# A change to a kernel

A Trainium2 kernel in raw Bass. Each change is traced through the code before it is run; then its result is given, and at the end why.

## The inputs

From the reference program:

~~~python
D_MODEL = 1024
BATCH = 1
SEQ = 512
DEPTH = 2
DEC_BATCH = 1
DEC_SEQ = 64
PAST_LEN = 128
CHUNK = 64
N_A = DEPTH // 2
N_B = DEPTH - N_A
MLP_CHUNK = 128
GMLP_GROUPS = 8
D_GATE = D_MODEL
GMLP_GC = D_GATE // GMLP_GROUPS
N_HEADS = 16
N_KV_HEADS = 4
HEAD_DIM = D_MODEL // N_HEADS
GQA_GROUP = N_HEADS // N_KV_HEADS
WINDOW = 128
WIN_CHUNKS = WINDOW // CHUNK
PEER_HEADS = 8
N_KEYS = 128
N_EXPERTS = N_KEYS * N_KEYS
PEER_TOPK = 16
D_KEY = 256
D_HALF = D_KEY // 2
PEER_BLOCK = 512
EPS = 1e-6
NEG = -1e30
kernel_name = "yoco_gmlp_swa_sink_alibi_peer_stream_step"
_drawn_inputs = setup_inputs
def setup_inputs(seed: int = 0) -> dict:
    key = jax.random.key(seed)
    ks = jax.random.split(key, 24)
    f32 = jnp.float32
    nrm = lambda k, shape, s: jax.random.normal(k, shape, f32) * s
    w_cache = min(WINDOW, PAST_LEN)
    return {
        'x_prompt': nrm(ks[0], (BATCH, SEQ, D_MODEL), 1.0),
        'x_sample': nrm(ks[1], (DEC_BATCH, DEC_SEQ, D_MODEL), 1.0),
        'cache_k_win': nrm(ks[2], (DEC_BATCH, w_cache, N_KV_HEADS, HEAD_DIM), 1.0),
        'cache_v_win': nrm(ks[3], (DEC_BATCH, w_cache, N_KV_HEADS, HEAD_DIM), 1.0),
        'norm_mix': 1.0 + nrm(ks[4], (DEPTH, D_MODEL), 0.05),
        'norm_ffn': 1.0 + nrm(ks[5], (DEPTH, D_MODEL), 0.05),
        'gmlp_w_in': nrm(ks[6], (N_A, D_MODEL, 2 * D_GATE), D_MODEL ** -0.5),
        'gmlp_norm_v': 1.0 + nrm(ks[7], (N_A, D_GATE), 0.05),
        'gmlp_w_s': nrm(ks[8], (N_A, GMLP_GROUPS, MLP_CHUNK, MLP_CHUNK), MLP_CHUNK ** -0.5),
        'gmlp_b_s': 1.0 + nrm(ks[9], (N_A, GMLP_GROUPS, MLP_CHUNK), 0.1),
        'gmlp_w_out': nrm(ks[10], (N_A, D_GATE, D_MODEL), D_GATE ** -0.5),
        'norm_kv': 1.0 + nrm(ks[11], (D_MODEL,), 0.05),
        'w_kv': nrm(ks[12], (D_MODEL, 2 * N_KV_HEADS * HEAD_DIM), D_MODEL ** -0.5),
        'attn_w_q': nrm(ks[13], (N_B, D_MODEL, N_HEADS * HEAD_DIM), D_MODEL ** -0.5),
        'attn_sinks': nrm(ks[14], (N_B, N_HEADS), 0.5),
        'attn_w_o': nrm(ks[15], (N_B, N_HEADS * HEAD_DIM, D_MODEL), (N_HEADS * HEAD_DIM) ** -0.5),
        'peer_w_q': nrm(ks[16], (DEPTH, D_MODEL, PEER_HEADS * D_KEY), D_MODEL ** -0.5),
        'peer_sub_keys': nrm(ks[17], (DEPTH, PEER_HEADS, 2, N_KEYS, D_HALF), D_HALF ** -0.5),
        'peer_u': nrm(ks[18], (DEPTH, N_EXPERTS, D_MODEL), D_MODEL ** -0.5),
        'peer_v': nrm(ks[19], (DEPTH, N_EXPERTS, D_MODEL), 0.25),
        'norm_final': 1.0 + nrm(ks[20], (D_MODEL,), 0.05),
    }
def setup_inputs(seed=0):
    import zlib
    import numpy as np
    out = dict(_drawn_inputs(seed))
    spreads = {}
    factors = {'attn_sinks': 3.252}
    for name, (base, spread) in spreads.items():
        noise = np.random.default_rng([zlib.crc32(name.encode()), seed]).standard_normal(out[name].shape)
        drawn = base * np.exp(spread * noise) if base else spread * noise
        out[name] = __import__('jax').numpy.asarray(drawn.astype(out[name].dtype))
    for name, factor in factors.items():
        out[name] = (out[name] * factor).astype(out[name].dtype)
    return out
~~~

## The kernel

This version passes the check below. Parts that the changes do not touch are left out, as marked.

~~~python
from contextlib import ExitStack
import numpy as np
import concourse.bass as bass
from concourse import mybir
F32, F32R, F16, U32 = mybir.dt.float32, mybir.dt.float32r, mybir.dt.float16, mybir.dt.uint32
ALU = mybir.AluOpType
ACT = mybir.ActivationFunctionType
AX = mybir.AxisListType.X
P = 128
D, SEQ, DEC = 1024, 512, 64
T = SEQ + DEC
DT = D // P
TCS = [128, 128, 128, 128, 64]
NTC = len(TCS)
GROUPS = 8
# ... lines 16 to 57 left out
LOADS = ["ing", "outg", "pq0g", "ind", "outd", "pq0d", "kvd", "kvg", "qg", "og", "pq1g", "qd", "od", "pq1d"]
SPLIT = [name for name in LOADS if name[-1] == "g"]
G_MIX0, G_V, G_FFN0, G_KV, G_MIX1, G_FFN1, G_FIN = range(7)
NORM = {k: i for i, k in enumerate(("n0g", "n0d", "n1g", "n2g", "n1d", "n2d", "n3d", "n3g", "n4g", "n4d", "n5d", "n5g"))}
# ... lines 62 to 64 left out
PARTS = {k: i for i, k in enumerate(("mix0", "out", "ffn0", "kv", "mix1", "ffn1"))}
def count(name):
    return TILES[name[:-1]][1]
def plan():
# ... lines 69 to 103 left out
    norm("n0g")
# ... lines 105 to 128 left out
def program(nc, xT, ckT, cv, gains, lin, uvd, uvg0, uvg1, skT, wsT, bs, sinks, dist, ident_c, iota_a, scaled_c, rank_c,
# ... lines 130 to 134 left out
    with ExitStack() as ctx:
# ... lines 136 to 181 left out
        at = [0]
# ... lines 183 to 194 left out
        ws = at_("ws", 54272, [P, GROUPS, P], F32)
# ... lines 196 to 231 left out
        lo_done = [sem(f"lo_done{s}") for s in range(4)]
        consts_in, sample_in, attn_in, sk_in, icn_in = (sem(n) for n in (
            "consts_in", "sample_in", "attn_in", "sk_in", "icn_in"))
        x_in, xd_in, iota_in = [sem(f"x_in{dt}") for dt in range(DT)], sem("xd_in"), sem("iota_in")
        ones_done, ws_masked = sem("ones_done"), sem("ws_masked")
# ... lines 237 to 301 left out
        def wait_slot(eng, name, m):
            if m >= 4:
                last, k = name, m - 4
            elif name == "ing":
# ... lines 306 to 309 left out
            if last[-1] == "g":
                eng.wait_ge(lo_done[m % 4], LO[last] + k // 4 + 1)
# ... lines 312 to 316 left out
        def high(eng, copy, name, m):
            s = m % 4
            eng.wait_ge(raw_in[s], 16 * (KB[name] + m // 4 + 1))
            if m >= 4:
                eng.wait_ge(*tile_done(name, m - 4))
            elif name == "kvg":
                eng.wait_ge(sums_done, NPAIR)
            elif name != "ing":
                last = SPLIT[SPLIT.index(name) - 1]
                eng.wait_ge(*tile_done(last, count(last) - 4 + m))
            copy(wh[:, s, :], raw[:, s, :]).then_inc(hi_done[s], 1)
# ... lines 328 to 336 left out
        def _(sp):
            def linear(name, tiles=None):
                t0 = TILES[name[:-1]][0]
                for m in tiles or range(count(name)):
# ... lines 341 to 378 left out
            linear("ing", range(4))
            load_x("d")
            linear("ing", range(4, 16))
# ... lines 382 to 393 left out
        def _(pe):
            def tile_g(name, m, part=None):
                s = m % 4
                out = bank[s][:, 0:TG_]
                pe.wait_ge(lo_done[s], LO[name] + m // 4 + 1)
# ... lines 399 to 437 left out
            def gmlp(grp):
                for m in range(2 * DT):
                    tile(f"in{grp}", m, "mix0", xd, (nv_done, DT * APPLY["mix0d"]))
# ... lines 441 to 467 left out
                pe.wait_ge(ws_masked, 1)
                for q in range(GROUPS):
                    b = 4 + q % 4
                    pe.wait_ge(free[b], BASE[f"mix{grp}"][b] + q // 4)
                    for n, c in enumerate(CHUNKS[grp]):
                        mm = pe.matmul(bank[b][:, span(grp, c)], vn[grp][0:TCS[c], n, P * q:P * q + P],
                                       ws[0:TCS[c], q, 0:TCS[c]], start=(n == 0), stop=True, skip_group_check=True)
# ... lines 475 to 654 left out
            norm_sums("n0g")
# ... lines 656 to 758 left out
        def _(act):
# ... lines 760 to 768 left out
            def weight_high(name, m):
                high(act, lambda out, in_: act.activation(out, in_, ACT.Copy), name, m)
            def ahead(name, m):
                if m + 4 < count(name):
                    weight_high(name, m + 4)
                    return
                k = SPLIT.index(name) + 1
                if name != "pq0g" and k < len(SPLIT):
                    weight_high(SPLIT[k], m + 4 - count(name))
# ... lines 778 to 882 left out
                    for m in range(HP - 3, HP):
                        weights_at(l, f"top{m}")
            def weights_at(l, place):
                for s in early(l, place):
                    weight(l, s)
            def gates_high(l, c):
                b = 4 + c % 2
                act.wait_ge(full[b], BASE[f"gt{l}"][b] + 1)
                act.activation(gh[:, TCO[c]:TCO[c] + TCS[c]], bank[b][:, 0:TCS[c]], ACT.Copy,
                               scale=GS).then_inc(gh_done, 1)
            def gate_exp(l, n):
                c = ORDER[n]
                act.wait_ge(sub_done, NTC * l + n + 1)
                act.activation(ex[0:TCS[c]], ex[0:TCS[c]], ACT.Exp).then_inc(exp_done, 1)
            def to_w(l, m):
                b, c = 2 + m % 2, m // (TD // TB)
                act.wait_ge(full[b], BASE[f"bld{l}"][b] + m // 2 + 1)
                if m == 0:
                    act.wait_ge(h_out, 16 * (l + 1))
                if c >= 1:
                    act.wait_ge(a_done, NPAIR * l + m - PER + 1)
                act.activation(gate_block(c, m % PER), bank[b][:, :].rearrange("p (t j e) -> p j e t", t=TB, e=2),
                               ACT.Copy, scale=1.0 / GS).then_inc(free[b], 1)
            def gelu(l, i):
                act.wait_ge(full[i % 2], BASE[f"peer{l}"][i % 2] + i // 2 + 1)
                if i >= RING:
                    act.wait_ge(a_done, NPAIR * l + i - RING + 1)
                act.activation(scored(i), bank[i % 2][:, :], ACT.Gelu_apprx_tanh).then_inc(free[i % 2], 1)
            def weight(l, s):
                k = s % 8
                act.wait_ge(dot_done, NSTEP * l + s + 1)
                act.activation(act8[:, k:k + 1], dot[:, k:k + 1], ACT.Gelu_apprx_tanh).then_inc(act_done, 1)
                act.wait_ge(act_done, NSTEP * l + s + 1)
                act.activation(wgt[:, k:k + 1], act8[:, k:k + 1], ACT.Copy, scale=gateg[:, s:s + 1])\
                    .then_inc(wgt_done, 1)
            def experts(l):
                n = 0
                for i in range(2 if l else 3, NTC):
                    for k in range(FIRST[l][i]):
                        gelu(l, n + k)
                    n += FIRST[l][i]
                    gate_exp(l, i)
                    gelu(l, n)
                    weights_at(l, f"sel{i}")
                    n += 1
                for c in DC:
                    gates_high(l, c)
                for i in range(n, RING0 - 1):
                    gelu(l, i)
                n = max(n, RING0 - 1)
                weights_at(l, "hot0")
                for m in range(1, LEAD):
                    weights_at(l, f"hot{m}")
                    to_w(l, m - 1)
                    if m % 2 == 1 and n + m // 2 < RING - 1:
                        gelu(l, n + m // 2)
                for i in range(NPAIR):
                    todo = steps(l, i)
                    if i == NPAIR - 1:
                        act.wait_ge(full[7], BASE[f"peer{l}"][7] + 1)
                        for dt in range(DT):
                            act.wait_ge(dsum_done, DT * l + dt + 1)
                            square(f"n{3 + 2 * l}d", h[:, dt, COLS["d"]], dt)
                    for s in todo[:HEAD]:
                        weight(l, s)
                    if i + LEAD - 1 < NBLD:
                        to_w(l, i + LEAD - 1)
                    if i <= NPAIR - RING:
                        gelu(l, i + RING - 1)
                    for s in todo[HEAD:]:
                        weight(l, s)
            act.dma_start(ident[:, :], ident_c).then_inc(consts_in, 16)
            act.dma_start(gain[:, :, :], gains).then_inc(consts_in, 16)
            for dt in range(DT):
                act.wait_ge(x_in[dt], 16)
                square("n0g", h[:, dt, COLS["g"]], dt)
            root("n0g")
            act.dma_start(iotaA[:, :, :], iota_a).then_inc(iota_in, 16)
            act.dma_start(ws[:, :, :], wsT).then_inc(sample_in, 16)
            act.dma_start(bsb[:, :, :], bs.broadcast_to([P, GROUPS, P])).then_inc(sample_in, 16)
# ... lines 963 to 968 stand in the diff
            selection(0, "d", 2)
            experts(0)
            def squares_of_sums(l):
                root(f"n{3 + 2 * l}d")
                for dt in range(DT):
                    act.wait_ge(hsum_done, DT * l + dt + 1)
                    square(f"n{3 + 2 * l}g", h[:, dt, COLS["g"]], dt)
                root(f"n{3 + 2 * l}g")
            squares_of_sums(0)
            act.dma_start(ck[:, :, :], ckT).then_inc(attn_in, 16)
            act.dma_start(cvs[:, :], cv).then_inc(attn_in, 16)
            act.dma_start(dst[:, :], dist).then_inc(attn_in, 16)
            act.dma_start(snk[:, :], sinks.broadcast_to([P, HEADS])).then_inc(attn_in, 16)
            high_parts("kv", "kvg")
            for m in range(4):
                act.wait_ge(*tile_done("kvd", m))
                act.activation(kvs[:, m, COLS["d"]], bank[m][:, 0:TD], ACT.Copy).then_inc(free[m], 1)
                weight_high("kvg", m)
            for m in range(4):
                act.wait_ge(*tile_done("kvg", m))
                act.activation(kvs[:, m, COLS["g"]], bank[m][:, 0:TG_], ACT.Copy).then_inc(free[m], 1)
                ahead("kvg", m)
            high_parts("mix1", "mix1g")
            def queries(grp):
                for m in range(DT):
                    act.wait_ge(*tile_done(f"q{grp}", m))
                    act.activation(qT[grp][:, m, :], bank[m % 4][:, 0:SIZE[grp]], ACT.Copy,
                                   scale=DH ** -0.5).then_inc(free[m % 4], 1)
                    if grp == "g":
                        ahead("qg", m)
                    elif m == 4:
                        gate_exp(1, 0)
            queries("g")
            for b in range(4):
                act.wait_ge(free[b], BASE["kvg"][b] + 1)
            act.dma_start(kvT, kvs[:, :, SEQ - P:SEQ]).then_inc(out_done, 16)
            act.dma_start(kwin[:, :, DEC:P], kvs[:, 0:2, SEQ:T]).then_inc(out_done, 16)
            act.wait_ge(vnat_done, 3)
            act.dma_start(vwin[DEC:P, :], vnat[0:DEC, 4, :]).then_inc(out_done, 16)
            act.wait_ge(attn_in, 16 * 4)
            def att_exp(grp, n):
                j, c = UNITS[grp][n]
                w, wk, S, u = TCS[c], sum(keys(c)[1]), S_[grp], UNIT0[grp] + n
                for e in range(2):
                    hd = 4 * (2 * (j // 4) + e) + j % 4
                    act.wait_ge(nm_done, 2 * u + e + 1)
                    act.activation(S[0:w, n % SS, e, 0:wk], S[0:w, n % SS, e, 0:wk], ACT.Exp,
                                   bias=nm[0:w, n % SS, e, :], accum_out=den[0:w, n % SS, e, :]).then_inc(p_done, 1)
                    act.activation(es[0:w, n % SS, e, :], snk[0:w, hd:hd + 1], ACT.Exp,
                                   bias=nm[0:w, n % SS, e, :]).then_inc(es_done, 1)
            def att_copy(grp, n):
                j, c = UNITS[grp][n]
                w, wks, pT = TCS[c], keys(c)[1], pT_[grp]
                base = BASE[f"att{grp}"]
                act.wait_ge(full[2 + n % 2], base[2 + n % 2] + n // 2 + 1)
                if n >= 2:
                    act.wait_ge(full[4 + n % 2], base[4 + n % 2] + n // 2)
                if wks == [P, P]:
                    act.activation(pT[:, n % 2, :, :], bank[2 + n % 2][:, :].rearrange("p (a q) -> p a q", a=4),
                                   ACT.Copy).then_inc(free[2 + n % 2], 1)
                    return
                src = bank[2 + n % 2][:, :].rearrange("p (e m q) -> p e m q", e=2, m=2)
                dstp = pT[:, n % 2, :, :].rearrange("p (e m) q -> p e m q", e=2)
                for m, wk in enumerate(wks):
                    a = act.activation(dstp[0:wk, :, m, 0:w], src[0:wk, :, m, 0:w], ACT.Copy)
                a.then_inc(free[2 + n % 2], 1)
            def att_evac(grp, n):
                j, c = UNITS[grp][n]
                b = 4 + n % 2
                act.wait_ge(full[b], BASE[f"att{grp}"][b] + n // 2 + 1)
                if grp == "g":
                    act.activation(xh[:, j, span(grp, c)], bank[b][:, 0:TCS[c]], ACT.Copy).then_inc(oh_done, 1)
                else:
                    act.activation(xd[:, j, span(grp, c)], bank[b][:, 0:TCS[c]], ACT.Copy).then_inc(free[b], 1)
            def attention(grp):
                for n in range(len(UNITS[grp]) + 3):
                    if n < len(UNITS[grp]):
                        att_exp(grp, n)
                    if 0 <= n - 2 < len(UNITS[grp]):
                        att_copy(grp, n - 2)
                    if 0 <= n - 3:
                        att_evac(grp, n - 3)
                    if grp == "d":
                        weights_at(1, f"att{n}")
            attention("g")
            squares_of_h("n4g", "og")
            high_parts("ffn1", "ffn1g")
            selection(1, "g")
            queries("d")
            attention("d")
            squares_of_h("n4d", "od")
            selection(1, "d", 1)
            experts(1)
            squares_of_sums(1)
        @block.gpsimd
        def _(pool):
            def low_parts(k):
                for dt in range(0, DT, 2):
                    low_part(pool, k, dt, xl_done)
            def indices(l, grp):
                pool.wait_ge(top_done, tops(l, grp) + HP)
                for i, c in enumerate(ORDER):
                    if c not in CHUNKS[grp]:
                        continue
                    n = TCS[c]
                    t = ti[0:n, c, :, :].rearrange("p (h two) k -> p h two k", two=2)
                    pool.tensor_copy(t1[0:n, c], t[:, :, 0, :].rearrange("p h k -> p k h"))
                    pool.tensor_copy(t2[0:n, c], t[:, :, 1, :].rearrange("p h k -> p k h"))
                    pool.tensor_copy(d1[0:n, c, 0, :], t[:, :, 0, 0]).then_inc(t1_done, 1)
                    pool.wait_ge(t1_done, NTC * l + i + 1)
                    pool.tensor_tensor(d1[0:n, c, 1:TOPK, :], t1[0:n, c, 1:TOPK, :], t1[0:n, c, 0:TOPK - 1, :],
                                       ALU.subtract).then_inc(d1_done, 1)
            def gather(l, s):
                if s >= SLOTS:
                    pool.wait_ge(ax_done, NSTEP * l + s - SLOTS + 1)
                pool.indirect_dma_start(row(l, s), None, uvg[l],
                                        bass.IndirectOffsetOnAxis(idxg[:, s:s + 1], 0)).then_inc(g_in[s % SLOTS], 16)
            def experts(l):
                indices(l, "g")
                pool.wait_ge(gsel_done, len(GC) * l + 1)
                for s in range(SLOTS):
                    gather(l, s)
                pool.memset(acc[:, :, :], 0.0).then_inc(acc_zero, 1)
                for s in range(SLOTS, NSTEP):
                    if s % P == 0:
                        pool.wait_ge(gsel_done, len(GC) * l + s // P + 1)
                    if s == BEFORE_TOP[l] + 2:
                        indices(l, "d")
# ... lines 1097 to 1109 stand in the diff
            def later_lows(name):
                for m in range(4, count(name)):
                    s = m % 4
# ... lines 1113 to 1120 stand in the diff
                pool.wait_ge(xh_done, DT + q + 1)
                pool.tensor_tensor(xl[:, q, :], vT["g"][:, q, :], xh[:, q, :].bitcast(F32), ALU.subtract)\
                    .then_inc(xl_done, 1)
            later_lows("outg")
            first_lows("pq0g")
            low_parts(PARTS["ffn0"])
            later_lows("pq0g")
            experts(0)
            low_parts(PARTS["kv"])
            first_lows("kvg")
            first_lows("qg")
            low_parts(PARTS["mix1"])
            later_lows("qg")
            first_lows("og")
            for n, (j, c) in enumerate(UNITS["g"]):
                w, wk, S = TCS[c], sum(keys(c)[1]), S_["g"]
                pool.wait_ge(rin_done, n + 1)
                for e in range(2):
                    pool.tensor_scalar(S[0:w, n % SS, e, 0:wk], S[0:w, n % SS, e, 0:wk], rin[0:w, n % SS, e, :], None,
                                       ALU.mult).then_inc(pn_done, 1)
            later_lows("og")
            first_lows("pq1g")
            low_parts(PARTS["ffn1"])
            later_lows("pq1g")
            experts(1)
        @block.vector
        def _(dve):
            def variance(name):
                b, cols, n = NBANK[name], COLS[name[-1]], SIZE[name[-1]]
                dve.wait_ge(full[b], BASE[name][b] + 1)
                dve.tensor_scalar(rstd[:, cols], bank[b][:, 0:n], 1.0 / D, EPS, ALU.mult, ALU.add).then_inc(var_done, 1)
            def inverse(name):
                k, b, cols = NORM[name], NBANK[name], COLS[name[-1]]
                dve.wait_ge(std_done, k + 1)
                dve.reciprocal(rstd[:, cols], rstd[:, cols]).then_inc(rstd_done, 1)
                dve.wait_ge(rstd_done, k + 1)
                dve.nop().then_inc(free[b], 1)
            def stats(name):
                variance(name)
                inverse(name)
            def apply(gi, grp, src, out, part=None, pieces=range(DT)):
                for dt in pieces:
                    dve.scalar_tensor_tensor(out=out(dt), in0=src(dt), scalar=gain[:, gi, dt:dt + 1],
                                             in1=rstd[:, COLS[grp]], op0=ALU.mult, op1=ALU.mult).then_inc(nv_done, 1)
                    if part is not None and dt >= 3 and dt % 2 == 1:
                        low_part(dve, PARTS[part], dt - 2, xo_done)
                if part is not None:
                    low_part(dve, PARTS[part], DT - 1, xo_done)
            def normed(norm, gi, grp, part=None):
                if norm is not None:
                    stats(norm)
                x = xf if grp == "g" else xd
                apply(gi, grp, lambda dt: h[:, dt, COLS[grp]], lambda dt: x[:, dt, :], part)
            def gmlp(grp):
                n, u, v = SIZE[grp], uT[grp], vT[grp]
                stats(f"n1{grp}")
                apply(G_V, grp, lambda dt: v[:, dt, :], lambda dt: v[:, dt, :])
                for k, c in enumerate(CHUNKS[grp]):
                    dve.wait_ge(full[5], BASE[f"vtr{grp}"][5] + k + 1)
                    dve.tensor_copy(vn[grp][0:TCS[c], k, 512:D], bank[5][0:TCS[c], :]).then_inc(free[5], 1)
                dve.wait_ge(free[4], BASE[f"vtr{grp}"][4] + len(CHUNKS[grp]))
                dve.wait_ge(free[5], BASE[f"vtr{grp}"][5] + len(CHUNKS[grp]))
                dve.nop().then_inc(vnat_done, 1)
                dve.wait_ge(sample_in, 32)
                if grp == "d":
                    steps_at(0, "mix")
                for q in range(GROUPS):
                    b = 4 + q % 4
                    dve.wait_ge(full[b], BASE[f"mix{grp}"][b] + q // 4 + 1)
                    ins = dve.tensor_tensor(v[:, q, 0:2 * P].rearrange("p (c n) -> p c n", c=2),
                                            bank[b][:, 0:2 * P].rearrange("p (c n) -> p c n", c=2),
                                            bsb[:, q, None, :].broadcast_to([P, 2, P]), ALU.add)
                    if grp == "g":
                        ins = dve.tensor_tensor(v[:, q, 2 * P:n], bank[b][:, 2 * P:n], bsb[:, q, 0:DEC], ALU.add)
                    ins.then_inc(free[b], 1)
                    dve.wait_ge(free[b], BASE[f"mix{grp}"][b] + q // 4 + 1)
                    dve.tensor_tensor(v[:, q, :], v[:, q, :], u[:, q, :], ALU.mult).then_inc(mixu_done, 1)
            def add_to_h(l, name):
                grp = name[-1]
                for m in range(DT):
# ... lines 1201 to 1350 left out
                ins.then_inc(b_one, 1)
            def gate_product(l, i):
                dve.wait_ge(free[i % 2], BASE[f"peer{l}"][i % 2] + i // 2 + 1)
                for b in (2, 3):
                    dve.wait_ge(free[b], BASE[f"bld{l}"][b] + TD // TB // 2 * (i // PER + 1))
                if i >= 2:
                    dve.wait_ge(sums_done, NPAIR * l + i - 1)
                dve.tensor_tensor(a[:, i % 2, :].rearrange("p (e j t) -> p e j t", e=2, t=TB),
                                  scored(i).rearrange("p (e j t) -> p e j t", e=2, t=TB),
                                  gate_block(i // PER + 1, i % PER).rearrange("p j e t -> p e j t"),
                                  ALU.mult).then_inc(a_done, 1)
            def dot_x(l, s):
                u = row(l, s)[:, 0:D]
                dve.wait_ge(*landed(l, s))
                dve.tensor_tensor_reduce(u, u, xrow[:, min(s // P, 2), :],
                                         1.0, 0.0, ALU.mult, ALU.add, dot[:, s % 8:s % 8 + 1]).then_inc(dot_done, 1)
            def axpy(l, s):
                n = min(s // P, 2)
                dve.wait_ge(wgt_done, NSTEP * l + s + 1)
                dve.wait_ge(ax_done, NSTEP * l + s)
                dve.scalar_tensor_tensor(out=acc[:, n, :], in0=row(l, s)[:, D:RD], scalar=wgt[:, s % 8:s % 8 + 1],
                                         in1=acc[:, n, :], op0=ALU.mult, op1=ALU.add).then_inc(ax_done, 1)
            def gathered(l, s):
                dot_x(l, s)
                if s == 0:
                    dve.wait_ge(acc_zero, l + 1)
                else:
                    axpy(l, s - 1)
            def experts(l):
                dve.wait_ge(iota_in, 16)
                for c in DC:
                    take(l, c)
                for m in range(LEAD):
                    one_hot(l, m)
                    steps_at(l, f"hot{m}")
                gate_product(l, 0)
                for i in range(NPAIR):
                    if i + LEAD < NBLD:
                        one_hot(l, i + LEAD)
                    todo = steps(l, i)
                    if i == NPAIR - 1:
                        dense_to_h(l)
                    head = HEAD if i < NPAIR - RING else 0
                    for s in todo[:head]:
                        gathered(l, s)
                    if i + 1 < NPAIR:
                        gate_product(l, i + 1)
                    for s in todo[head:]:
                        gathered(l, s)
                axpy(l, NSTEP - 1)
                gathered_to_h(l)
            def dense_to_h(l):
                dve.wait_ge(h_in, 16 * (l + 1))
                for dt in range(DT):
                    b = 4 + dt // 2
                    dve.wait_ge(full[b], BASE[f"peer{l}"][b] + 1)
                    dve.tensor_tensor(h[:, dt, 0:TD], hx[:, dt, 0:TD], bank[b][:, TD * (dt % 2):TD * (dt % 2) + TD],
                                      ALU.add).then_inc(dsum_done, 1)
                    if dt % 2 == 1:
                        dve.wait_ge(dsum_done, DT * l + dt + 1)
                        dve.nop().then_inc(free[b], 1)
            def gathered_to_h(l):
                norm = f"n{3 + 2 * l}d"
                variance(norm)
                for dt in range(DT):
                    b = dt % 3
                    dve.wait_ge(full[b], BASE[f"fin{l}"][b] + dt // 3 + 1)
                    dve.tensor_tensor(h[:, dt, TD:T], hx[:, dt, TD:T], bank[b][:, 0:T - TD], ALU.add).then_inc(free[b], 1)
                    dve.wait_ge(free[b], BASE[f"fin{l}"][b] + dt // 3 + 1)
                    dve.nop().then_inc(hsum_done, 1)
                    if dt == 1:
                        inverse(norm)
                    if dt >= 2:
                        dense_out(l, [dt - 2])
                dense_out(l, range(DT - 2, DT))
            def dense_out(l, pieces):
                apply((G_KV, G_FIN)[l], "d", lambda dt: h[:, dt, COLS["d"]], lambda dt: (xd, h)[l][:, dt, 0:TD],
                      pieces=pieces)
            step = 0
            for b in range(8):
# ... lines 1431 to 1439 stand in the diff
            normed("n2g", G_FFN0, "g", "ffn0")
            step = best_keys(0, "g", step)
            step = choose(0, 0, step)
            step = choose(0, 1, step)
            steps_at(0, "two")
            gmlp("d")
            add_to_h(0, "outd")
            normed("n2d", G_FFN0, "d")
            step = choose(0, 2, step)
            step = best_keys(0, "d", step)
            for i in (3, 4):
                step = choose(0, i, step)
                steps_at(0, f"sel{i}")
            experts(0)
            normed("n3g", G_KV, "g", "kv")
            for b in range(4):
                dve.wait_ge(*tile_done("kvg", b))
            normed(None, G_MIX1, "g", "mix1")
            for c in range(NTC):
                b = 6 + c % 2
                dve.wait_ge(full[b], BASE["vn"][b] + c // 2 + 1)
                dve.tensor_copy(vnat[0:TCS[c], c, :], bank[b][0:TCS[c], 0:KVH * DH]).then_inc(free[b], 1)
            dve.wait_ge(free[6], BASE["vn"][6] + 3)
            dve.wait_ge(free[7], BASE["vn"][7] + 2)
            dve.nop().then_inc(vnat_done, 1)
            dve.wait_ge(attn_in, 16 * 4)
            def att_max(grp, n):
                j, c = UNITS[grp][n]
                w, (c0, wks) = TCS[c], keys(c)
                wk, S, u = sum(wks), S_[grp], UNIT0[grp] + n
                base = BASE[f"att{grp}"]
                if n >= SS:
                    b = 2 + (n - SS) % 2
                    dve.wait_ge(full[b], base[b] + (n - SS) // 2 + 1)
                for e in range(2):
                    b = n % 2 + 6 * e
                    dve.wait_ge(full[b], base[b] + n // 2 + 1)
                    hd = 4 * (2 * (j // 4) + e) + j % 4
                    slope = 2.0 ** (-8.0 * (hd + 1) / HEADS)
                    dve.scalar_tensor_tensor(out=S[0:w, n % SS, e, 0:wk], in0=dst[0:w, c0:c0 + wk], scalar=-slope,
                                             in1=bank[b][0:w, 0:wk], op0=ALU.mult, op1=ALU.add).then_inc(free[b], 1)
                for e in range(2):
                    b = n % 2 + 6 * e
                    dve.wait_ge(free[b], base[b] + n // 2 + 1)
                dve.tensor_reduce(mx[0:w, n % SS, :, 0], S[0:w, n % SS, :, 0:wk], AX, ALU.max).then_inc(mx_done, 1)
                dve.wait_ge(mx_done, u + 1)
                for e in range(2):
                    hd = 4 * (2 * (j // 4) + e) + j % 4
                    dve.tensor_scalar(nm[0:w, n % SS, e, :], mx[0:w, n % SS, e, :], snk[0:w, hd:hd + 1], -1.0,
                                      ALU.max, ALU.mult).then_inc(nm_done, 1)
            def att_norm(grp, n):
                c = UNITS[grp][n][1]
                w, wk, S, u = TCS[c], sum(keys(c)[1]), S_[grp], UNIT0[grp] + n
                dve.wait_ge(p_done, 2 * u + 2)
                dve.wait_ge(es_done, 2 * u + 2)
                dve.tensor_tensor(den[0:w, n % SS], den[0:w, n % SS], es[0:w, n % SS], ALU.add).then_inc(den_done, 1)
                dve.wait_ge(den_done, u + 1)
                dve.reciprocal(rin[0:w, n % SS], den[0:w, n % SS]).then_inc(rin_done, 1)
                if grp == "d":
                    dve.wait_ge(rin_done, u + 1)
                    for e in range(2):
                        dve.tensor_scalar(S[0:w, n % SS, e, 0:wk], S[0:w, n % SS, e, 0:wk], rin[0:w, n % SS, e, :],
                                          None, ALU.mult).then_inc(pn_done, 1)
            def att_low(n):
                j, c = UNITS["g"][n]
                dve.wait_ge(oh_done, n + 1)
                dve.tensor_tensor(xl[:, j, span("g", c)], bank[4 + n % 2][:, 0:TCS[c]],
                                  xh[:, j, span("g", c)].bitcast(F32), ALU.subtract).then_inc(free[4 + n % 2], 1)
            def attention(grp):
                for n in range(len(UNITS[grp]) + 4):
                    if n < len(UNITS[grp]):
                        att_max(grp, n)
                    if 0 <= n - 1 < len(UNITS[grp]):
                        att_norm(grp, n - 1)
                    if 0 <= n - 4 and grp == "g":
                        att_low(n - 4)
                    if grp == "d":
                        steps_at(1, f"att{n}")
            attention("g")
            add_to_h(1, "og")
            normed("n4g", G_FFN1, "g", "ffn1")
            normed(None, G_MIX1, "d")
# ... lines 1522 to 1525 left out
            normed("n4d", G_FFN1, "d")
# ... lines 1527 to 1536 left out
def kernel(**inputs):
# ... lines 1538 to 1540 left out
    def tiles(w):
# ... lines 1542 to 1546 left out
    lin = np.concatenate([tiles(w) for w in (f["gmlp_w_in"][0], f["gmlp_w_out"][0], f["peer_w_q"][0], f["w_kv"],
# ... lines 1548 to 1597 left out
~~~

## The check

Each version is built for the chip and then run in the instruction-level simulator with its race detector on. The run must end, and the outputs must be finite and agree with the reference within bounds. A version can fail by a data race, a semaphore race, a deadlock, NaN or inf, wrong values, a read of memory that it has not written, or a refusal by the build. The simulator fills memory that was never written with NaN and refuses most reads of bytes that still belong to an earlier tile.

## Change 1, to the kernel above

~~~diff
--- before.py
+++ after.py
@@ -963,6 +963,8 @@
             act.dma_start(kwin[:, :, 0:DEC], ckT[:, :, DEC:P]).then_inc(out_done, 16)
             act.dma_start(vwin[0:DEC, :], cv[DEC:P, :]).then_inc(out_done, 16)
             high_parts("mix0", "mix0g")
+            for m in (2, 3):
+                weight_high("ing", m)
             gmlp("g")
             selection(0, "g")
             gmlp("d")
@@ -1097,13 +1099,10 @@
                     gather(l, s)
             pool.memset(ones[:, :], 1.0).then_inc(ones_done, 1)
             pool.wait_ge(ones_done, 1)
-            pool.wait_ge(sample_in, 16 * 2)
-            pool.memset(ws[64:P, :, 0:64], 0.0).then_inc(ws_masked, 1)
-            pool.wait_ge(ws_masked, 1)
-            def first_lows(name):
+            def first_lows(name, tiles=range(4)):
                 if name == "kvg":
                     pool.wait_ge(ax_done, NSTEP)
-                for m in range(4):
+                for m in tiles:
                     pool.wait_ge(hi_done[m], LO[name] + 1)
                     pool.tensor_tensor(wl[:, m, :], raw[:, m, :], wh[:, m, :].bitcast(F32),
                                        ALU.subtract).then_inc(lo_done[m], 1)
@@ -1113,8 +1112,13 @@
                     pool.wait_ge(hi_done[s], LO[name] + m // 4 + 1)
                     pool.tensor_tensor(wl[:, s, :], raw[:, s, :], wh[:, s, :].bitcast(F32),
                                        ALU.subtract).then_inc(lo_done[s], 1)
-            first_lows("ing")
+            first_lows("ing", range(2))
             low_parts(PARTS["mix0"])
+            first_lows("ing", range(2, 4))
+            pool.wait_ge(lo_done[3], 1)
+            pool.wait_ge(sample_in, 16 * 2)
+            pool.memset(ws[64:P, :, 0:64], 0.0).then_inc(ws_masked, 1)
+            pool.wait_ge(ws_masked, 1)
             later_lows("ing")
             first_lows("outg")
             for q in range(GROUPS):
@@ -1431,9 +1435,11 @@
                 dve.nop().then_inc(free[b], 1)
             dve.wait_ge(consts_in, 16 * 2)
             dve.tensor_tensor(fold[:, :], ident[:, 0:DEC], ident[:, DEC:P], ALU.add).then_inc(fold_done, 1)
-            for m in range(4):
-                high(dve, dve.tensor_copy, "ing", m)
-            normed("n0g", G_MIX0, "g", "mix0")
+            high(dve, dve.tensor_copy, "ing", 0)
+            variance("n0g")
+            high(dve, dve.tensor_copy, "ing", 1)
+            inverse("n0g")
+            normed(None, G_MIX0, "g", "mix0")
             normed("n0d", G_MIX0, "d")
             gmlp("g")
             add_to_h(0, "outg")
~~~

### Trace

1. The hunks, in order.
- Hunk 1 (ScalarE): adds `weight_high("ing", m)` for m = 2, 3 after `high_parts("mix0", "mix0g")`. Touches `raw[:, 2:4]`, `wh[:, 2:4]`, `raw_in[2..3]`, `hi_done[2..3]`.
- Hunk 2 (GpSimd): removes the `sample_in` wait, the `ws` memset and the `ws_masked` wait from the top; `first_lows` gains a `tiles` argument.
- Hunk 3 (GpSimd): lows 0, 1, then `low_parts(PARTS["mix0"])`, then lows 2, 3, a new wait `lo_done[3] >= 1`, then the moved `ws` block. Touches `wl`, `xl`, `ws`, `lo_done`, `xl_done`, `sample_in`, `ws_masked`.
- Hunk 4 (VectorE): highs only for m = 0, 1, interleaved with `variance("n0g")` and `inverse("n0g")`; `normed` is called with `norm=None`. Touches `wh[:, 0:2]`, `rstd`, `bank[NBANK["n0g"]]`, `var_done`, `std_done`, `rstd_done`, `free[b]`.

2. Counts on `hi_done`. Before: VectorE gave one increment to each of slots 0 to 3. After: slots 0, 1 from VectorE, slots 2, 3 from ScalarE. In `high`, name "ing" with m < 4 takes none of the three branches, so the only wait is `raw_in[s] >= 16 * (KB["ing"] + 1)`; m = 2 gives s = 2, m = 3 gives s = 3. Each slot still gets one first increment. "ing" is first in `SPLIT`, and the new `lo_done[3] >= 1` agrees with `LO["ing"] = 0`.

Could `hi_done[s] >= 1` be met by a different increment? The second increment on slot s is `weight_high("ing", s + 4)` through `ahead`, which waits `raw_in[s]` for the second load and `tile_done("ing", s)`. That load sits behind `wait_slot`: `lo_done[m % 4] >= LO[last] + k // 4 + 1`, for m = 4, k = 0, value 1. `lo_done[s]` reaches 1 only after `hi_done[s]` reached 1. The first increment is therefore unique on every slot, slots 0, 1 included, where VectorE gives the first increment and ScalarE the later ones, as before.

3. Legality of the ScalarE copy. `act.activation(wh[:, s, :], raw[:, s, :], ACT.Copy)` is SBUF to SBUF on ScalarE, the engine's own read and write ports, with the operand shapes of slot s unchanged. `raw[:, 2]` and `raw[:, 3]` are written by `linear("ing", range(4))` on SP and the read waits on `raw_in[s]`. Neighbours on ScalarE: before it `high_parts` writes `xh`, after it `gmlp("g")` evacuates banks; neither names `wh[:, 2:4]` before `tile_done("ing", 2)`. Whether `wh` overlays an earlier buffer lies in lines left out. If the rounding of the high part differs between engines, `wl = raw - wh.bitcast(F32)` is taken from the `wh` actually stored, so the sum high plus low is preserved.

4. Can the new order deadlock at the start? Chain with real events.
- SP: loads ing 0 to 3 with no dependence on compute for "ing", m < 4 (the branch body is left out), then `load_x("d")`, then m = 4 waits `lo_done[0] >= 1`.
- ScalarE: squares wait `x_in[dt]`; `root("n0g")` needs the variance (`var_done`; body left out).
- VectorE: high 0 waits `raw_in[0]`; `variance` waits `full[b]`, from PE's `norm_sums("n0g")`, which needs the squares; high 1 waits `raw_in[1]`; `inverse` waits `std_done >= NORM["n0g"] + 1 = 1`, from `root`. `root` depends on `variance`, which is already issued. No cycle.
- VectorE `apply` gives `nv_done` 1 to 8; ScalarE `high_parts("mix0")` follows from it; then highs 2, 3.
- GpSimd: lows 0, 1 wait `hi_done[0]`, `hi_done[1]` from VectorE; `low_parts(0)` waits on ScalarE's high parts; lows 2, 3 wait ScalarE's new copies, issued straight after `high_parts`.
None of these ScalarE instructions waits on a GpSimd event in the printed lines. `low_part(dve, ...)` inside `apply` needs the high parts only, which precede the new copies. PE tile m waits `lo_done[m]`, all of which arrive.

5. VectorE same-engine hazards. The Trainium skill, "VectorE: DVE Perf Modes", warns that consecutive VectorE instructions are not read-after-write safe without a semaphore. `variance` writes `rstd[:, cols]`, then high 1 touches `wh[:, 1]` and `raw[:, 1]` only. `reciprocal` is behind `std_done`, which descends from `var_done`. `apply` reads `rstd` after `dve.wait_ge(rstd_done, k + 1)` in `inverse`. `normed(None, ...)` skips `stats`, so `var_done`, `rstd_done` and `free[b]` each still get one increment for n0g, in the same order relative to n0d.

6. The moved memset: what waits went with it? `sample_in >= 32` moved along. It covers both DMAs on that semaphore (`ws` and `bsb`, 16 each), so 32 is the full count and the memset follows the load of `ws`. The reader on PE has `pe.wait_ge(ws_masked, 1)` before the mix matmuls. Cycle? PE reaches that wait after 16 "in" tiles; the memset needs `lo_done[3] >= 1` and `sample_in`, neither of which depends on PE. The DMAs are issued after `root("n0g")`, before `high_parts`. `later_lows("ing")` now sits behind the memset and supplies tiles 4 to 15 as soon as it completes; m = 4 waits `hi_done[0] >= 2`, m = 15 waits `hi_done[3] >= 4`. The operand is unchanged: partitions 64 to 127, SBUF.

7. Did the removed position of `sample_in >= 32` protect anything on GpSimd? Before, that wait gave GpSimd's first lows an ordering after the `var_done` wait in ScalarE's `root("n0g")`, and hence after the squares and PE's norm sums. Now low 0 writes `wl[:, 0]` behind `hi_done[0]` only, possibly while squares still run. This would matter if `wl` overlaid the squares' scratch or another buffer that the squares, the norm sums or the variance use; the addresses are left out. `wl` is rewritten during later norms in the linears of `SPLIT`, which speaks for its own storage during this phase. Reads `raw[:, m]` and `wh[:, m]` are ordered through `hi_done[m]`, whose producer waited on `raw_in[m]`.

8. GpSimd neighbours. The Trainium skill, "GPSIMD Engine Reference", states that consecutive Pool instructions are no barrier between cores. New adjacencies: the `ones` memset then low 0, separated by `pool.wait_ge(ones_done, 1)`; low 1 then `low_parts` (`wl` against `xl`, `xh`, `xf`: disjoint); `low_parts` then low 2; low 3 then the memset, separated by `pool.wait_ge(lo_done[3], 1)`; memset then `later_lows`, separated by `pool.wait_ge(ws_masked, 1)`. In `later_lows`, the rewrite of `wl[:, 0]` follows `hi_done[0] >= 2`, which follows `tile_done("ing", 0)`, the last read of the old `wl[:, 0]`. `xl_done` increments keep their order, since `low_parts(0)` is still the first user.

9. VectorE now runs ahead to `normed("n0d")` without having waited on `raw_in[2]`, `raw_in[3]`. It does not read `raw` there; `gmlp` keeps its own `dve.wait_ge(sample_in, 32)` for `bsb`.

10. Weighing. Semaphore counts are unchanged, no wait cycle appears, and each moved access keeps its guard. The riskiest new access is ScalarE's write of `wh[:, 2]` and `wh[:, 3]` with GpSimd's read of them, closed by `eng.wait_ge(raw_in[s], ...)` and `pool.wait_ge(hi_done[m], LO[name] + 1)`; next is the late `ws` memset, closed by `sample_in >= 32` and `pe.wait_ge(ws_masked, 1)`. The residual risk is an overlay in the omitted address map. The version is expected to pass.

Verdict before the run: it passes the check (chance of passing: 88 in 100).

### Result

The version passed the check. It also gave the right result on a Trainium2 chip.

## Why change 1 passed

A near version failed with a data race:

~~~text
RaceCondition: Serialization hazard (Pool instruction with Q7 core 4 writing SBUF partitions 64-79 then Pool instruction with Q7 core 0 writing SBUF partitions 64-79): the earlier instruction is Pool instruction #14 and engine Pool is only synchronized with Pool instructions through #5 when the current instruction issues; two Q7 cores both reading, or both writing, the same 16 SBUF partitions at the same time can corrupt data and hang the Pool engine (seen on trn2 hardware). Make the Pool engine wait for the earlier instruction's completion before it issues the current one.
Earlier instruction:
[cut]
~~~

From that version to this one:

~~~diff
--- before.py
+++ after.py
@@ -1116,6 +1116,8 @@
             low_parts(PARTS["mix0"])
             first_lows("ing", range(2, 4))
+            pool.wait_ge(lo_done[3], 1)
             pool.wait_ge(sample_in, 16 * 2)
             pool.memset(ws[64:P, :, 0:64], 0.0).then_inc(ws_masked, 1)
+            pool.wait_ge(ws_masked, 1)
             later_lows("ing")
             first_lows("outg")
~~~

The weak place was the new position of `pool.memset(ws[64:P, :, 0:64], 0.0)`. It now stands between two 128-partition Pool subtractions that write `wl`.

The deciding rule comes from the message: two Q7 cores writing the same 16 SBUF partitions at once can corrupt data and hang Pool, whatever the bytes. Cores are counted from the operand's start partition. For `wl[:, m, :]`, start 0, partitions 64-79 fall to core 4. For the memset, start 64, they fall to core 0. That is the order in the message, and the memset is the only printed Pool write that starts at partition 64, so it is the later instruction. The earlier one is a Pool write before it that starts at partition 0, such as a subtraction of `first_lows` or `low_parts`; its text is cut, so the message does not show which. `sample_in >= 32` counts DMAs and says nothing about the earlier Pool subtractions of `first_lows` and `low_parts`.

`pool.wait_ge(lo_done[3], 1)` keeps it right: the preceding subtraction has completed on all eight cores before the memset issues. `pool.wait_ge(ws_masked, 1)` guards the reverse order into `later_lows("ing")`; no version lacking only one of the two waits is shown. The Trainium skill, "GPSIMD Engine Reference", agrees that consecutive Pool instructions are no barrier between cores, but gives only the stale-read case. In the earlier kernel the same memset stood between `pool.wait_ge(ones_done, 1)` and `pool.wait_ge(ws_masked, 1)`.

The trace in hindsight. The forecast was right. Step 8 decided it by naming both waits around the memset, but it tested neighbours by tensor ("disjoint") and never derived core 4 against core 0; those other neighbours are safe likely because their cores map alike. Step 10 credits the memset to `sample_in` and PE's wait, omitting `lo_done[3]`, and it ranks the memset below ScalarE's write of `wh`, although the near version failed at the memset.

Step 6 is false in "neither of which depends on PE": `lo_done[3]` follows `high_parts("mix0")`, and the `sample_in` DMAs follow `root("n0g")`; both descend from PE's `norm_sums("n0g")`. That precedes the "in" tiles, so no cycle arises.

Steps 2, 3, 4 and 7 rested on left-out lines (`LO`, `wait_slot`, `root`, `low_part`, addresses). The race-detector run reported no overlay conflict, and the chip result was right.

To carry over. When a Pool instruction with a nonzero start partition is moved next to Pool instructions that start at partition 0, work out which core reads and which core writes each 16-partition group, and check for a wait or an explicit drain that shows the earlier instruction complete on both sides, even where the tensors are disjoint.
